# A change to a kernel

A Trainium2 kernel in Tile for eight cores. Each change is traced through the code before it is run; then its result is given, and at the end why.

## The inputs

From the reference program:

~~~python
D_MODEL = 1024
BATCH = 1
SEQ = 512
DEPTH = 1
ATTN_HEADS = 8
ATTN_HEAD_DIM = 64
ATTN_QK = ATTN_HEADS * 2 * ATTN_HEAD_DIM
ATTN_V = ATTN_HEADS * 2 * ATTN_HEAD_DIM
Q_BLOCK = 128
REL_BUCKETS = 32
REL_MAX_DIST = 128
SSM_EXPAND = 2
SSM_INNER = SSM_EXPAND * D_MODEL
SSM_HEAD_DIM = 64
SSM_HEADS = SSM_INNER // SSM_HEAD_DIM
SSM_GROUPS = 8
SSM_HEADS_PER_GROUP = SSM_HEADS // SSM_GROUPS
SSM_STATE = 128
SSM_CONV = 4
SSM_CHUNK = 128
SSM_CONV_DIM = SSM_INNER + 2 * SSM_GROUPS * SSM_STATE
FFN_DIM = ((8 * D_MODEL // 3 + 127) // 128) * 128
FFN_CONV = 3
N_BRANCHES = 2
IN_PROJ_SIZES = (ATTN_QK, ATTN_QK, ATTN_V, SSM_INNER, SSM_CONV_DIM, 2 * SSM_HEADS, N_BRANCHES * D_MODEL)
IN_PROJ_DIM = 2 * ATTN_QK + ATTN_V + SSM_INNER + SSM_CONV_DIM + 2 * SSM_HEADS + N_BRANCHES * D_MODEL
RMS_EPS = 1e-6
kernel_name = "hybrid_diffattn_bissd_convglu"
~~~

The reference program's inputs, by name, type and shape, before any split over the cores:

~~~text
x: bfloat16 [1, 512, 1024]
norm1_w: bfloat16 [1, 1024]
w_in: bfloat16 [1, 1024, 11328]
q_norm_w: bfloat16 [1, 64]
k_norm_w: bfloat16 [1, 64]
rel_bias: bfloat16 [32, 8]
lambda_q1: bfloat16 [1, 64]
lambda_k1: bfloat16 [1, 64]
lambda_q2: bfloat16 [1, 64]
lambda_k2: bfloat16 [1, 64]
subln_w: bfloat16 [1, 128]
w_attn_out: bfloat16 [1, 1024, 1024]
ssm_conv_w: bfloat16 [1, 4, 4096]
ssm_conv_b: bfloat16 [1, 4096]
dt_bias_f: bfloat16 [1, 32]
a_log_f: bfloat16 [1, 32]
dt_bias_b: bfloat16 [1, 32]
a_log_b: bfloat16 [1, 32]
d_skip: bfloat16 [1, 32]
ssm_norm_w: bfloat16 [1, 2048]
w_ssm_out: bfloat16 [1, 2048, 1024]
w_out: bfloat16 [1, 1024, 1024]
norm2_w: bfloat16 [1, 1024]
w_ffn_up: bfloat16 [1, 1024, 5632]
ffn_conv_w: bfloat16 [1, 3, 5632]
ffn_conv_b: bfloat16 [1, 5632]
w_ffn_down: bfloat16 [1, 2816, 1024]
~~~

## The kernel

This version passes the check below. Parts that the changes do not touch are left out, as marked.

~~~python
import heapq
from contextlib import ExitStack
import numpy as np
import ml_dtypes
import concourse.bass as bass
from concourse import mybir
AX = ("core_a", "core_b", "hbm")
FP = mybir.dt.float32
BF = mybir.dt.bfloat16
HF = mybir.dt.float16
ACT = mybir.ActivationFunctionType
ALU = mybir.AluOpType
EPS = 1e-6
LAMBDA_INIT = 0.8 - 0.6 * 1.0
GROUP = [list(range(8))]
def input_shard_spec():
    return {
        "rel_bias": (None, AX),
        "dt_bias_f": (None, AX),
        "dt_bias_b": (None, AX),
        "a_log_f": (None, AX),
        "a_log_b": (None, AX),
# ... lines 23 to 26 left out
def _bucket_onehot():
    d = np.arange(1024) - 511
    n = np.abs(d)
    b = np.minimum(n, 8)
    for t in (12, 16, 23, 32, 46, 64, 91):
        b = b + (n >= t)
    b = b + np.where(d > 0, 16, 0)
    return (np.arange(32)[:, None] == b[None, :]).astype(ml_dtypes.bfloat16)
def _constants():
    i = np.arange(128)
    r, c = i[:, None], i[None, :]
    mats = [r == c, r > c, r < c, r <= c, r >= c, np.ones((128, 128)), (r // 64) == (c // 64)]
    return np.concatenate([np.asarray(m, dtype=np.float32) for m in mats], axis=1).astype(ml_dtypes.bfloat16)
def _run_chains(chains):
    heap = []
    for i, ch in enumerate(chains):
        heap.append((next(ch), i, ch))
    heapq.heapify(heap)
    while heap:
        _, i, ch = heapq.heappop(heap)
        t = next(ch, None)
        if t is not None:
            heapq.heappush(heap, (t, i, ch))
def kernel(tc, ins, outs):
    nc = tc.nc
    out = outs[0]
    pid = nc.partition_id()
    const_d = nc.inline_tensor(_constants(), name="const_mats")
    onehot_d = nc.inline_tensor(_bucket_onehot(), name="bucket_onehot")
    toep_d = nc.dram_tensor("toep_scratch", [128 * 1025], BF)
    w_in = ins["w_in"][0]
    V, A, G, T = nc.vector, nc.scalar, nc.gpsimd, nc.tensor
    with ExitStack() as es:
        P = es.enter_context(tc.sbuf_pool(name="sb", bufs=1))
        W = es.enter_context(tc.sbuf_pool(name="wk", bufs=2))
        PS = es.enter_context(tc.psum_pool(name="ps", bufs=8))
        E = mybir.EngineType
        def psum(name="ps", dtype=FP, shape=None):
            return PS.tile(shape or [128, 512], dtype, name=name, tag="ps")
        def sb(shape, dtype, name, tag=None):
            return P.tile(shape, dtype, name=name, tag=tag or name)
        w1b = sb([128, 1024], BF, "w1b")
        x_sb = sb([128, 4, 1024], BF, "x_sb")
        xv = ins["x"][0].rearrange("(r p) d -> p r d", p=128)
        cm = sb([128, 7, 128], BF, "cm")
        nc.sync.dma_start(out=w1b[:], in_=ins["norm1_w"][0].partition_broadcast(128))
        for r in range(4):
            eng = nc.scalar if r % 2 == 0 else nc.sync
            eng.dma_start(out=x_sb[:, r, :], in_=xv[:, r, :])
        A.preload_act_table_set("natural_log_exp_and_others")
        G.dma_start(out=cm[:], in_=const_d[:, :].rearrange("p (a b) -> p a b", a=7))
        ident, Us, Ub, Vf, Vb, ones, blk = (cm[:, i, :] for i in range(7))
        def wtile(name, n):
            return sb([128, 8, n], BF, name)
        def wcols(dst, off, n):
            nc.sync.dma_start(
                out=dst, in_=w_in[:, bass.ds(off, n)].rearrange("(k p) n -> p k n", p=128)
            )
        wq, wk, wv, wdt = wtile("wq", 128), wtile("wk_", 128), wtile("wv", 128), wtile("wdt", 8)
# ... lines 86 to 117 left out
        G.dma_start(out=tab[:], in_=ins["rel_bias"][:, :])
        oneh_t = sb([128, 1152], BF, "oneh")
        oneh = oneh_t[0:32, 0:1024]
        G.dma_start(out=oneh, in_=onehot_d[:, :])
        G.dma_start(out=vA[0:8, :], in_=scw[:, bass.ds(pid * 256, 256)].rearrange("k (j c) -> k j c", j=2))
# ... lines 123 to 126 left out
        G.dma_start(out=vA[16:18, :], in_=ins["ssm_norm_w"][0].rearrange("(j c) -> j c", j=2))
        G.dma_start(out=vA[18:19, :], in_=ins["subln_w"][:, :])
# ... lines 129 to 138 left out
        G.dma_start(out=cbr[0:1, 0:256], in_=scb[:, bass.ds(pid * 256, 256)])
# ... lines 140 to 145 left out
        def late_vectors():
            yield 21.0
            G.dma_start(out=dsk[:], in_=ins["d_skip"][0].partition_broadcast(128))
            for i, nm in enumerate(("lambda_q1", "lambda_k1", "lambda_q2", "lambda_k2")):
                G.dma_start(out=lamv[:, i, :], in_=ins[nm][0].partition_broadcast(128))
            yield 30.0
            G.dma_start(out=vB[0:8, 0:128], in_=ins["norm2_w"][0].rearrange("(j c) -> j c", j=8))
            G.dma_start(
                out=vB[8:14, 0:352],
                in_=ins["ffn_conv_w"][0].rearrange("k (s c) -> k s c", s=2)[:, :, bass.ds(pid * 352, 352)],
            )
            G.dma_start(
                out=fbr[0:1, :].rearrange("o (s c) -> o s c", s=2),
                in_=ins["ffn_conv_b"].rearrange("o (s c) -> o s c", s=2)[:, :, bass.ds(pid * 352, 352)],
            )
        Wa = sb([128, 8, 1024], BF, "Wa")
        Ws = sb([128, 16, 1024], BF, "Ws")
        for k in range(0, 8, 2):
            nc.sync.dma_start(
                out=Wa[:, k : k + 2, :],
                in_=ins["w_attn_out"][0, k * 128 : k * 128 + 256, :].rearrange("(q p) n -> p q n", p=128),
            )
        for k in range(0, 16, 2):
            nc.sync.dma_start(
                out=Ws[:, k : k + 2, :],
                in_=ins["w_ssm_out"][0, k * 128 : k * 128 + 256, :].rearrange("(q p) n -> p q n", p=128),
            )
        Wo, Wd = [], []
        Wup = sb([128, 8, 704], BF, "Wup", "x_sb")
        wupv = ins["w_ffn_up"][0].rearrange("(k p) (s c) -> p k s c", p=128, s=2)
        for k in range(8):
            nc.sync.dma_start(
                out=Wup[:, k, :].rearrange("p (s c) -> p s c", s=2), in_=wupv[:, k, :, bass.ds(pid * 352, 352)]
            )
        xown = sb([128, 1024], BF, "xown", "w1b")
        def late_weights():
            yield 45.0
            G.memset(xown[64:128], 0.0)
            nc.sync.dma_start(out=xown[0:64], in_=ins["x"][0][bass.ds(pid * 64, 64), :])
            for i, (k0, kn, tg) in enumerate(
                ((0, 1, "wq"), (1, 1, "wk_"), (2, 2, "wBC"), (4, 2, "wx"), (6, 2, "wz"))
            ):
                t = sb([128, kn, 1024], BF, f"Wo{i}", tg)
                nc.sync.dma_start(
                    out=t[:],
                    in_=ins["w_out"][0, k0 * 128 : (k0 + kn) * 128, :].rearrange("(q p) n -> p q n", p=128),
                )
                Wo.extend(t[:, q, :] for q in range(kn))
            Wd01 = sb([128, 2, 1024], BF, "Wd01", "wg")
            nc.sync.dma_start(
                out=Wd01[:], in_=ins["w_ffn_down"][0, 0:256, :].rearrange("(q p) n -> p q n", p=128)
            )
            Wd2 = sb([128, 1024], BF, "Wd2", "wv")
            nc.sync.dma_start(out=Wd2[0:96, :], in_=ins["w_ffn_down"][0, 256:352, :])
            Wd.extend([Wd01[:, 0, :], Wd01[:, 1, :], Wd2[:]])
        def tvec(src, name, cols=1):
            t = sb([128, cols, 32], FP, name)
            pt = psum("pv", BF, [128, cols, 128])
            for c in range(cols):
                T.transpose(pt[:, c, :], src[:, c * 128 : c * 128 + 128], ident)
            V.tensor_copy(t[:], pt[:, :, 0:32])
            return t
        def a2a(dst, src):
            with tc.collective(replica_groups=GROUP, shared_outs=[dst], sems=1) as cc:
                inc = cc.remote_dma_broadcast_einops(
                    dst, src, remote_sem=cc.sems[0], rearrange="R p S f -> S p R f"
                )
                cc.wait_inc(cc.sems[0], inc, acquire=[dst])
        def ag(dst, src):
            with tc.collective(replica_groups=GROUP, shared_outs=[dst], sems=1) as cc:
                inc = cc.remote_dma_broadcast_einops(dst, src, remote_sem=cc.sems[0], repeat="R p f -> S p R f")
                cc.wait_inc(cc.sems[0], inc, acquire=[dst])
        X = {}
        hT = sb([128, 8, 512], HF, "hT")
        ss = sb([128, 4], FP, "ss")
        rst = sb([128, 4], FP, "rst")
        def norm1(r):
            t = 12.0 + 0.95 * r
            yield t
            junk = W.tile([128, 1024], BF, name="junk", bufs=1)
            xn = W.tile([128, 1024], HF, name="xn", bufs=2)
            if r < 3:
                A.activation(junk[:], x_sb[:, r, :], ACT.Square, accum_out=ss[:, r : r + 1])
                V.tensor_tensor(out=xn[:], in0=x_sb[:, r, :], in1=w1b[:], op=ALU.mult)
# ... lines 230 to 235 left out
            A.activation(rst[:, r : r + 1], ss[:, r : r + 1], ACT.Ln, scale=1.0 / 1024, bias=epsc[:, 0:1])
            A.activation(rst[:, r : r + 1], rst[:, r : r + 1], ACT.Exp, scale=-0.5)
            yield t + 1.0
            dr = W.tile([128, 128], HF, name="dr")
            V.tensor_scalar(out=dr[:], in0=ident, scalar1=rst[:, r : r + 1], scalar2=None, op0=ALU.mult)
            pts = []
            for hf in range(2):
# ... lines 243 to 250 left out
        def projT(w, a, n=128):
            p = psum("pp")
            for k in range(8):
                T.matmul(p[0:n, :], w[:, k, a : a + n], hT[:, k, :], start=(k == 0), stop=(k == 7))
            return p
        def bias():
            yield 16.6
            tabb = sb([32, 128], BF, "tabb")
            V.tensor_copy(tabb[:], tab[:].to_broadcast([32, 128]))
            tvb = sb([128, 1152], BF, "tvb")
            for h in range(2):
                p = psum("ptb")
                T.matmul(p[:], tabb[:], oneh[:, h * 512 : h * 512 + 512], start=True, stop=True)
                if h == 0:
                    A.copy(tvb[:, h * 512 : h * 512 + 512], p[:])
                else:
                    V.tensor_copy(tvb[:, h * 512 : h * 512 + 512], p[:])
            td = toep_d[:]
            G.dma_start(out=td.rearrange("(p m) -> p m", m=1025)[:, 0:1024], in_=tvb[:, 0:1024])
            yield 23.0
            X["Bw"] = Bw = sb([128, 896], BF, "Bw")
            G.dma_start(out=Bw[:], in_=td[0 : 128 * 1024].rearrange("(p m) -> p m", m=1024)[:, 127:1023])
        dgA = sb([128, 16, 128], BF, "dgA")
        dgD = sb([128, 2, 128], BF, "dgD")
        conv_cols = {"B": [8, 10, 12, 14], "C": [9, 11, 13, 15], "x0": [0, 2, 4, 6], "x1": [1, 3, 5, 7]}
# ... lines 276 to 316 left out
        def qk(i):
            yield 18.5 + 2.1 * i
            p = projT((wq, wk)[i], 0)
            yield 20.7 + 2.1 * i
            sq = W.tile([128, 512], BF, name="sq")
            A.activation(sq[:], p[:], ACT.Square)
            yield 22.9 + 0.6 * i
            p2 = psum("pn")
            T.matmul(p2[:], blk, sq[:], start=True, stop=True)
            rs = W.tile([128, 512], FP, name="rs")
            A.activation(rs[:], p2[:], ACT.Ln, scale=1.0 / 64, bias=epsc[:, 0:1])
            A.activation(rs[:], rs[:], ACT.Exp, scale=-0.5)
            X[f"qk{i}"] = t = sb([128, 512], HF, f"qk{i}")
            V.scalar_tensor_tensor(
                out=t[:], in0=p[:], scalar=(wqk[:, 0:1] if i == 0 else 1.0), in1=rs[:], op0=ALU.mult, op1=ALU.mult
            )
# ... lines 333 to 361 left out
                op0=ALU.mult, op1=ALU.mult,
            )
        def silu_from(p, name, n=128, tag=None):
            th = W.tile([128, 512], BF, name="th")
            A.activation(th[0:n], p[0:n, :], ACT.Tanh)
            t = sb([128, 512], BF, name, tag)
            V.scalar_tensor_tensor(
                out=t[0:n], in0=th[0:n], scalar=1.0, in1=p[0:n, :], op0=ALU.add, op1=ALU.mult
            )
            return t
        def conv(i):
            nm, w, a, bo = (
                ("B", wBC, 0, 256), ("C", wBC, 128, 384), ("x0", wx, 0, 0), ("x1", wx, 128, 128)
            )[i]
            t = 25.6 + 3.4 * i - (1.3 if i else 0.0)
            yield t
            p = projT(w, a)
            yield t + 2.2
            pad = pads[nm]
            A.copy(pad[:, 2:514], p[:])
            yield t + 4.2
            pc = psum("pc")
            for k in range(4):
                T.matmul(pc[:], dgA[:, conv_cols[nm][k], :], pad[:, k : k + 512], start=(k == 0), stop=False)
            T.matmul(pc[:], cbr[:, bo : bo + 128], one512[:], start=False, stop=True)
            yield t + 5.5
            X[nm] = silu_from(pc, f"cv_{nm}")
        def zproj(j):
            t = 38.6 + 2.1 * j
            yield t
            p = projT(wz, 128 * j)
            yield t + 2.2
            th = W.tile([128, 512], BF, name="th")
            A.activation(th[:], p[:], ACT.Tanh, scale=0.5)
            X[f"z{j}"] = zt = sb([128, 512], BF, f"zs{j}")
            V.scalar_tensor_tensor(out=zt[:], in0=th[:], scalar=1.0, in1=p[:], op0=ALU.add, op1=ALU.mult)
        snd_g = sb([128, 8, 2, 64], BF, "snd_g")
        rcv_g = sb([128, 8, 2, 64], BF, "rcv_g")
        def gates():
            for j in range(2):
                yield 42.8 + 2.1 * j
                p = projT(wg, 128 * j)
                A.activation(snd_g[:, :, j, :], p[:].rearrange("p (s c) -> p s c", s=8), ACT.Tanh, scale=0.5)
            yield 47.5
            A.preload_act_table_set("natural_log_exp_and_others")
            a2a(rcv_g[:].rearrange("p r j c -> p r (j c)"), snd_g[:].rearrange("p r j c -> p r (j c)"))
        snd_o = sb([128, 8, 64], BF, "snd_o")
        rcv_o = sb([128, 8, 64], BF, "rcv_o")
        def attention():
# ... lines 411 to 418 left out
            for i in range(4):
# ... lines 420 to 429 left out
                yield t + 0.6
                lgs = []
                for m in range(2):
                    lg = W.tile([128, 512], FP, name="lg", bufs=3)
                    V.tensor_tensor_reduce(
                        out=lg[:], in0=pp[m][:], in1=Bw[:, 384 - 128 * i : 896 - 128 * i], scale=1.0,
                        scalar=-3.0e38, op0=ALU.add, op1=ALU.max, accum_out=mx[:, i, m : m + 1],
# ... lines 437 to 453 left out
            AT = sb([128, 4, 512], BF, "AT")
# ... lines 455 to 469 left out
            for kb in range(4):
                T.matmul(pO[:], v_sb[:, kb, :], AT[:, kb, :], start=(kb == 0), stop=(kb == 3))
            yield 48.0
            sqo = W.tile([128, 512], BF, name="sq")
            A.activation(sqo[:], pO[:], ACT.Square)
            pn = psum("pn")
            T.matmul(pn[:], ones, sqo[:], start=True, stop=True)
            rs = W.tile([128, 512], FP, name="rs")
            A.activation(rs[:], pn[:], ACT.Ln, scale=1.0 / 128, bias=epsc[:, 0:1])
            A.activation(rs[:], rs[:], ACT.Exp, scale=-0.5)
            V.scalar_tensor_tensor(
# ... lines 481 to 489 left out
        def decays():
# ... lines 491 to 502 left out
            for c in range(4):
                yield 31.0 + 2.0 * c
                pD = psum("pD")
                for d, (lh, m) in enumerate(((Us, Vf), (Ub, Vb))):
                    vd = W.tile([128, 4, 128], BF, name=f"vd{d}")
                    V.tensor_tensor(
                        out=vd[:], in0=m.unsqueeze(1).to_broadcast([128, 4, 128]),
                        in1=da[:, c, d * 4 : d * 4 + 4].unsqueeze(2).to_broadcast([128, 4, 128]), op=ALU.mult,
# ... lines 511 to 514 left out
        S = [sb([128, 4, 256], BF, f"S{d}") for d in range(2)]
# ... lines 516 to 518 left out
        def cb_b():
            yield 34.2
            pcb = psum("pcb", FP, [128, 4, 128])
            BT, CT = X["B"], X["C"]
            for c in range(4):
                T.matmul(
                    pcb[:, c, :], BT[:, c * 128 : c * 128 + 128], CT[:, c * 128 : c * 128 + 128], start=True, stop=True
                )
            for d, m in ((0, Vf), (1, Vb)):
                V.tensor_tensor(
                    out=cbm[d][:], in0=pcb[:], in1=m.unsqueeze(1).to_broadcast([128, 4, 128]), op=ALU.mult
                )
            X["Bs"] = Bs = sb([128, 4, 128], BF, "Bs")
            p = psum("ptB", BF, [128, 4, 128])
            for c in range(4):
                T.transpose(p[:, c, :], BT[:, c * 128 : c * 128 + 128], ident)
            A.copy(Bs[:], p[:])
        def ssd():
# ... lines 537 to 555 left out
            def scaled(eng, dst, w, c):
                eng.tensor_tensor(
                    out=dst, in0=xs[:, c, :].rearrange("p (h q) -> p h q", h=4),
                    in1=w.unsqueeze(2).to_broadcast([128, 4, 64]), op=ALU.mult,
                )
# ... lines 561 to 563 left out
            for c in range(4):
                yield 42.0 + 1.4 * c
                for d in range(2):
                    scaled(V, xdt[d][:, c], dt[:, c, d * 4 : d * 4 + 4], c)
                for d in range(2):
                    M = W.tile([128, 4, 128], BF, name=f"M{d}")
                    V.tensor_tensor(
                        out=M[:], in0=Ds[c][:], in1=cbm[d][:, c, :].unsqueeze(1).to_broadcast([128, 4, 128]),
                        op=ALU.mult,
# ... lines 573 to 579 left out
        def states():
            for i in range(3):
# ... lines 582 to 599 left out
                for d in range(2):
                    c = i + 1 if d == 0 else 2 - i
                    pi = psum("pi", FP, [128, 256])
                    T.matmul(pi[:], X["C"][:, c * 128 : c * 128 + 128], S[d][:, c, :], start=True, stop=True)
                    yi = W.tile([128, 256], BF, name=f"yi{d}")
                    V.tensor_tensor(
                        out=yi[:].rearrange("p (h q) -> p h q", h=4), in0=pi[:].rearrange("p (h q) -> p h q", h=4),
                        in1=(gf if d == 0 else gb)[:, c, :].unsqueeze(2).to_broadcast([128, 4, 64]), op=ALU.mult,
# ... lines 608 to 615 left out
        def ynorm():
            yield 52.0
            pY = X["pY"]
            pn = psum("pn")
            yz = []
            for j in range(2):
                t = sb([128, 512], FP, f"yz{j}")
                V.tensor_tensor(out=t[:], in0=X[f"z{j}"][:], in1=pY[j][:], op=ALU.mult)
                yz.append(t)
                sq = W.tile([128, 512], BF, name="sq")
                A.activation(sq[:], t[:], ACT.Square)
                T.matmul(pn[:], ones, sq[:], start=(j == 0), stop=(j == 1))
            rs = W.tile([128, 512], FP, name="rs")
            A.activation(rs[:], pn[:], ACT.Ln, scale=1.0 / 256, bias=epsc[:, 1:2])
            A.activation(rs[:], rs[:], ACT.Exp, scale=-0.5)
            for j in range(2):
                V.scalar_tensor_tensor(
                    out=snd_y[:, :, j, :], in0=yz[j][:].rearrange("p (s c) -> p s c", s=8), scalar=wsn[:, j : j + 1],
                    in1=rs[:].rearrange("p (s c) -> p s c", s=8), op0=ALU.mult, op1=ALU.mult,
                )
            a2a(rcv_y[:].rearrange("p r j c -> p r (j c)"), snd_y[:].rearrange("p r j c -> p r (j c)"))
        def ffn_consts():
            yield 49.0
            X["vBT"] = vBT = tvec(vB, "vBT", 3)
            X["dgF"] = dgF = [sb([128, 9, 128], BF, f"dgF{s}", ("oneh", "tvb")[s]) for s in range(2)]
            for j in range(3):
                yield 56.0 + j
                for s in range(2):
                    for k in range(3):
                        G.tensor_scalar(
                            out=dgF[s][:, k * 3 + j, :], in0=ident, scalar1=vBT[:, j, 8 + 2 * k + s : 9 + 2 * k + s],
                            scalar2=(0.5 if s == 0 else 1.0), op0=ALU.mult, op1=ALU.mult,
                        )
                if j == 0:
                    V.tensor_scalar(out=fbr[:, 0:352], in0=fbr[:, 0:352], scalar1=0.5, scalar2=None, op0=ALU.mult)
# ... lines 651 to 699 left out
            X["rcv_h"] = rcv_h = sb([128, 8, 8, 64], BF, "rcv_h", "hT")
# ... lines 701 to 708 left out
        def ffn(j):
# ... lines 710 to 712 left out
            for s in range(2):
                yield t + 2.1 * s
                a = 352 * s + 128 * j
                p = psum("pu")
                for k in range(8):
                    T.matmul(
                        p[0:n, :].rearrange("p (r c) -> p r c", r=8), Wup[:, k, a : a + n], X["rcv_h"][:, :, k, :],
                        start=(k == 0), stop=(k == 7),
                    )
                pad = sb([128, 514], BF, f"padf{j}{s}", (("xdt0", "xdt1"), ("xw0", "xw1"), ("yz0", "yz1"))[j][s])
# ... lines 723 to 744 left out
        def down():
# ... lines 746 to 770 left out
            for half in range(2):
# ... lines 772 to 777 left out
                        T.matmul(o, rcv_d[half][:, r, mm, :], ident, start=False, stop=(r == 7))
                A.copy(fin[:, half, :], pf[0:64, :])
                ag(rcv_f[:, half], fin[:, half, :])
                eng = nc.sync if half else nc.scalar
                eng.dma_start(out=ov[:, :, half * 512 : half * 512 + 512], in_=rcv_f[:, half])
        with tc.manual_schedule(engines={E.PE, E.Activation, E.DVE, E.Pool}):
            _run_chains(
                [norm1(r) for r in range(4)]
                + [late_vectors(), late_weights(), bias(), vectors(), qk(0), qk(1), vdt()]
                + [conv(i) for i in range(4)]
                + [zproj(0), zproj(1), gates(), attention(), decays(), cb_b(), ssd(), states(), ynorm()]
                + [ffn_consts(), outproj(), ffn(0), ffn(1), ffn(2), down()]
            )
~~~

## The check

Each version is built for the chip and then run in the instruction-level simulator with its race detector on. The run must end, and the outputs must be finite and agree with the reference within bounds. A version can fail by a data race, a semaphore race, a deadlock, NaN or inf, wrong values, a read of memory that it has not written, or a refusal by the build. The simulator fills memory that was never written with NaN and refuses most reads of bytes that still belong to an earlier tile. Tile gives a tile its slot at its first write; tiles of one tag take their slots in the order in which the code first writes them, while other ready work may be reordered; a deadlock over slots is found when the kernel is built. The race detector takes semaphore waits and drains, with what follows from them, as order. Queue order serves between TensorE's matmuls and transposes, except in the row-tile case below; on another engine it does not order a compute instruction's write after an earlier compute instruction's read, whatever the distance. It also counts as data races, when nothing orders them, two engines on one PSUM bank and 32-partition quadrant, reads included; two matmuls from different row tiles of one tiling mode into one bank and quadrant; and two Pool instructions in which different Q7 cores both read or both write the same 16 partitions, the cores being counted from each operand's start partition. A wait on an engine's compute instruction covers its earlier compute instructions. Most reads of SBUF or PSUM bytes last written under another tensor's name are refused, padding included.

## Change 1, to the kernel above

~~~diff
--- before.py
+++ after.py
@@ -1,4 +1,4 @@
-import heapq
+import re
 from contextlib import ExitStack
 import numpy as np
 import ml_dtypes
@@ -37,16 +37,275 @@
     r, c = i[:, None], i[None, :]
     mats = [r == c, r > c, r < c, r <= c, r >= c, np.ones((128, 128)), (r // 64) == (c // 64)]
     return np.concatenate([np.asarray(m, dtype=np.float32) for m in mats], axis=1).astype(ml_dtypes.bfloat16)
-def _run_chains(chains):
-    heap = []
-    for i, ch in enumerate(chains):
-        heap.append((next(ch), i, ch))
-    heapq.heapify(heap)
-    while heap:
-        _, i, ch = heapq.heappop(heap)
-        t = next(ch, None)
-        if t is not None:
-            heapq.heappush(heap, (t, i, ch))
+class _Ref:
+    def __init__(self, vt, chain, idx):
+        self.vt, self.chain, self.idx = vt, chain, idx
+    def __getitem__(self, key):
+        k = key if isinstance(key, tuple) else (key,)
+        p = k[0] if isinstance(k[0], slice) else slice(None)
+        lo = 0 if p.start is None else p.start
+        hi = self.vt.shape[0] if p.stop is None else p.stop
+        q = slice(lo // 32, -(-hi // 32)) if (lo, hi) != (0, self.vt.shape[0]) else slice(None)
+        return _Ref(self.vt, self.chain + [("get", k)], self.idx[(q,) + k[1:]])
+    def rearrange(self, pattern, **sizes):
+        left, right = (s.strip() for s in pattern.split("->"))
+        toks = lambda s: [g.strip("()").split() for g in re.findall(r"\([^)]*\)|\S+", s)]
+        shape, names = [], []
+        for g, n in zip(toks(left), self.idx.shape):
+            known = 1
+            for a in g:
+                known *= sizes.get(a, 1)
+            for a in g:
+                shape.append(sizes[a] if a in sizes and len(g) > 1 else n // known if len(g) > 1 else n)
+                names.append(a)
+        r = toks(right)
+        idx = self.idx.reshape(shape).transpose([names.index(a) for g in r for a in g])
+        out, i = [], 0
+        for g in r:
+            n = 1
+            for _ in g:
+                n *= idx.shape[i]
+                i += 1
+            out.append(n)
+        return _Ref(self.vt, self.chain + [("rearrange", pattern, sizes)], idx.reshape(out))
+    def unsqueeze(self, d):
+        return _Ref(self.vt, self.chain + [("unsqueeze", d)], np.expand_dims(self.idx, d))
+    def to_broadcast(self, shape):
+        return _Ref(self.vt, self.chain + [("to_broadcast", shape)], self.idx)
+    def real(self):
+        ap = self.vt.tile
+        for c in self.chain:
+            if c[0] == "get":
+                ap = ap[c[1] if len(c[1]) > 1 else c[1][0]]
+            elif c[0] == "rearrange":
+                ap = ap.rearrange(c[1], **c[2])
+            else:
+                ap = getattr(ap, c[0])(c[1])
+        return ap
+class _Tile(_Ref):
+    def __init__(self, shape, dtype, name, tag, make, slots):
+        n = max(1, shape[0] // 32)
+        idx = np.arange(n * int(np.prod(shape[1:]))).reshape([n] + list(shape[1:]))
+        super().__init__(self, [], idx)
+        self.shape, self.dtype, self.name, self.tag, self.make, self.slots = shape, dtype, name, tag, make, slots
+        self.size, self.tile, self.slot, self.uses, self.left = idx.size, None, None, [], 0
+class _Op:
+    def __init__(self, eng, fn, args, kw, cost, outs, ins, order=None):
+        self.eng, self.calls, self.cost, self.outs, self.ins = eng, [(fn, args, kw)], cost, outs, ins
+        self.deps, self.users, self.done, self.bias, self.order = {}, [], None, 0.0, order
+        self.lat, self.asyn, self.hold, self.xfer, self.psums, self.kind = 0.2, False, False, None, [], None
+class _Program:
+    LAT = {"PE": 0.21, "ACT": 0.19, "DVE": 0.12, "POOL": 0.15, "SP": 0.0}
+    def __init__(self):
+        self.ops, self.access, self.tags, self.bias = [], {}, {}, 0.0
+    def record(self, op):
+        same = self.ops[-1] if self.ops else None
+        vt = op.outs[0].vt if op.outs else None
+        if (
+            op.eng == "PE" and same is not None and same.eng == "PE" and same.outs[0].vt is vt
+            and not getattr(same, "closed", False)
+        ):
+            same.calls += op.calls
+            same.cost += op.cost
+            target = same
+        else:
+            op.i = len(self.ops)
+            op.bias = self.bias
+            self.ops.append(op)
+            target = op
+        for ref, w in [(r, True) for r in op.outs] + [(r, False) for r in op.ins]:
+            t = ref.vt
+            mask = np.zeros(t.size, bool)
+            mask[ref.idx.ravel()] = True
+            acc = self.access.setdefault(id(t), [])
+            if not acc:
+                self.first_touch(t, target)
+            for o, ow, om in acc:
+                if o is not target and (w or ow) and not (w and ow and o.asyn and op.asyn) and (om & mask).any():
+                    target.deps[o] = True
+            if w and not op.asyn:
+                acc[:] = [a for a in acc if a[0] is target or (a[2] & ~mask).any()]
+            acc.append((target, w, mask))
+            if target not in t.uses:
+                t.uses.append(target)
+        return target
+    def first_touch(self, t, op):
+        lst = self.tags.setdefault(t.tag, [])
+        lst.append(t)
+        t.prev = lst[-1 - t.slots] if t.slots > 0 and len(lst) > t.slots else None
+    def run(self, t0, order_tags=("SP",)):
+        ops = self.ops
+        for lst in self.tags.values():
+            for t in lst:
+                if t.prev is not None:
+                    for u in t.uses:
+                        for o in t.prev.uses:
+                            if o is not u and o not in u.deps and o.i < u.i:
+                                u.deps[o] = True
+        phase, members, load = [], [], None
+        for o in ops:
+            if o.kind == "load":
+                for m in members:
+                    o.deps.setdefault(m, False)
+                if load is not None:
+                    o.deps.setdefault(load, False)
+                load, members = o, []
+            elif o.kind is not None:
+                members.append(o)
+                o.deps.setdefault(load, False)
+        last = {}
+        for o in ops:
+            if o.order is not None:
+                if o.order in last:
+                    o.deps.setdefault(last[o.order], False)
+                last[o.order] = o
+        for o in ops:
+            for d in o.deps:
+                d.users.append(o)
+        for o in reversed(ops):
+            o.prio = o.cost + o.lat + max((u.prio for u in o.users), default=0.0)
+        for o in ops:
+            o.prio += o.bias
+            o.wait = len(o.deps)
+        psum = [t for t in self.tags.get("ps", [])]
+        for t in psum:
+            t.left = len(t.uses)
+        free = {e: t0 for e in ("PE", "ACT", "DVE", "POOL", "SP")}
+        dma_free = t0
+        slot_free = [t0] * 8
+        ready = [o for o in ops if o.wait == 0]
+        out = []
+        while ready:
+            best = {}
+            ests = []
+            for o in ready:
+                est = free[o.eng]
+                for d, data in o.deps.items():
+                    est = max(est, d.vis if data and (d.eng != o.eng or d.asyn) else d.end)
+                need = [r.vt for r in o.outs if r.vt.tag == "ps" and r.vt.slot is None]
+                if need:
+                    s = min(range(8), key=lambda k: slot_free[k])
+                    if slot_free[s] == float("inf"):
+                        continue
+                    est = max(est, slot_free[s])
+                ests.append((est, o))
+                b = best.get(o.eng)
+                if b is None or est < b:
+                    best[o.eng] = est
+            assert ests, "no psum bank can be given to a ready instruction"
+            eng = min(best, key=lambda e: best[e])
+            est, o = max(
+                ((est, o) for est, o in ests if o.eng == eng and est <= best[eng] + 0.15),
+                key=lambda x: (x[1].prio - 3.0 * (x[0] - best[eng]), -x[1].i),
+            )
+            ready.remove(o)
+            o.start = est
+            for r in o.outs:
+                t = r.vt
+                if t.tag == "ps" and t.slot is None:
+                    t.slot = max(
+                        (k for k in range(8) if slot_free[k] <= est), key=lambda k: slot_free[k]
+                    )
+                    slot_free[t.slot] = float("inf")
+            if o.asyn:
+                o.end = est + o.issue
+                if o.xfer is not None:
+                    begin = max(dma_free, o.end + o.pre)
+                    dma_free = begin + o.xfer
+                    o.vis = dma_free + o.post
+                else:
+                    o.vis = o.end + o.post
+                if o.hold:
+                    o.end = o.vis
+            else:
+                o.end = est + o.cost
+                o.vis = o.end + self.LAT[o.eng]
+            free[o.eng] = o.end
+            out.append(o)
+            for t in o.psums:
+                t.left -= 1
+                t.freeat = max(getattr(t, "freeat", 0.0), o.vis)
+                if t.left == 0:
+                    slot_free[t.slot] = t.freeat
+            for u in o.users:
+                u.wait -= 1
+                if u.wait == 0:
+                    ready.append(u)
+        assert len(out) == len(ops), "cyclic order"
+        return out
+    def emit(self, order):
+        for o in order:
+            for fn, args, kw in o.calls:
+                for r in list(args) + list(kw.values()):
+                    if isinstance(r, _Ref) and r.vt.tile is None:
+                        r.vt.tile = r.vt.make(r.vt)
+                fix = lambda r: r.real() if isinstance(r, _Ref) else r
+                fn(*[fix(a) for a in args], **{k: fix(v) for k, v in kw.items()})
+class _Engine:
+    def __init__(self, prog, name, eng):
+        self._p, self._n, self._e = prog, name, eng
+    def __getattr__(self, fname):
+        fn = getattr(self._e, fname)
+        def call(*args, **kw):
+            kw = dict(kw)
+            extra_r, extra_w = kw.pop("reads", []), kw.pop("writes", [])
+            outs = [kw[k] for k in ("out", "accum_out") if isinstance(kw.get(k), _Ref)]
+            rest = list(args)
+            if "out" not in kw and rest:
+                outs.insert(0, rest.pop(0))
+            elif "out" in kw and not isinstance(kw["out"], _Ref):
+                pass
+            ins = [a for a in rest if isinstance(a, _Ref)]
+            ins += [v for k, v in kw.items() if k not in ("out", "accum_out") and isinstance(v, _Ref)]
+            outs = [o for o in outs if isinstance(o, _Ref)] + extra_w
+            ins += extra_r
+            op = _Op(self._n, fn, args, kw, self._cost(fname, outs, ins, kw), outs, ins)
+            op.asyn = fname == "dma_start"
+            if self._n == "ACT":
+                if fname.startswith("preload"):
+                    op.kind = "load"
+                elif ACT.Ln in args or ACT.Tanh in args:
+                    op.kind = "table"
+            if op.asyn:
+                ref = (outs or ins)[0]
+                quads = ref.idx.shape[0]
+                parts = min(ref.vt.shape[0], quads * 32)
+                row = ref.idx.size // quads * 2
+                run = getattr(self._p, "run_bytes", None) or row
+                op.xfer = parts * row / 330e3 * (2.0 if run < 512 else 1.0)
+                op.issue = {"SP": 0.57, "ACT": 0.57, "POOL": 0.95}[self._n]
+                op.pre, op.post, op.cost = 0.6, 1.6, 2.5 + op.xfer
+                if self._n == "SP":
+                    op.order = "SP"
+                self._p.run_bytes = None
+            op = self._p.record(op)
+            for r in outs + ins:
+                if r.vt.tag == "ps" and r.vt not in op.psums:
+                    op.psums.append(r.vt)
+            return op
+        return call
+    def _cost(self, fname, outs, ins, kw):
+        n = max([int(np.prod(r.idx.shape[1:])) for r in outs[:1]] + [1])
+        if self._n == "PE":
+            return max(n * 0.00047, 0.027) + (0.0 if n > 16 else -0.015)
+        if self._n == "ACT":
+            extra = sum(isinstance(kw.get(k), _Ref) for k in ("scale", "accum_out"))
+            if isinstance(kw.get("bias"), _Ref):
+                extra += 0.5
+            return 1.3 if fname.startswith("preload") else n / 1400 + 0.112 + 0.093 * extra
+        if self._n == "DVE":
+            if fname == "memset":
+                return n / 960 / (1 if n < 64 else 2) + 0.01
+            ps = any(r.vt.tag == "ps" or r.vt.dtype == FP for r in outs + ins)
+            wide = any(c[0] == "to_broadcast" for r in ins for c in r.chain)
+            if fname in ("tensor_tensor", "tensor_copy") and not ps and not wide:
+                return n / 1920 + 0.07
+            return n / 960 + (0.07 if n > 128 else 0.03)
+        if self._n == "POOL":
+            if fname == "tensor_tensor":
+                return n / 700 + 0.2
+            return n / 530 + 0.1 if fname != "memset" else n / 1400 + 0.05
+        return 0.1
 def kernel(tc, ins, outs):
     nc = tc.nc
     out = outs[0]
@@ -55,23 +314,35 @@
     onehot_d = nc.inline_tensor(_bucket_onehot(), name="bucket_onehot")
     toep_d = nc.dram_tensor("toep_scratch", [128 * 1025], BF)
     w_in = ins["w_in"][0]
-    V, A, G, T = nc.vector, nc.scalar, nc.gpsimd, nc.tensor
+    prog = _Program()
+    V, A, G, T, SY = (
+        _Engine(prog, n, e)
+        for n, e in (("DVE", nc.vector), ("ACT", nc.scalar), ("POOL", nc.gpsimd), ("PE", nc.tensor), ("SP", nc.sync))
+    )
     with ExitStack() as es:
         P = es.enter_context(tc.sbuf_pool(name="sb", bufs=1))
-        W = es.enter_context(tc.sbuf_pool(name="wk", bufs=2))
-        PS = es.enter_context(tc.psum_pool(name="ps", bufs=8))
+        PS = es.enter_context(tc.psum_pool(name="ps", bufs=1))
         E = mybir.EngineType
+        def make_ps(t):
+            return PS.tile(t.shape, t.dtype, name=t.name, tag=f"ps{t.slot}")
+        def make_sb(t):
+            return P.tile(t.shape, t.dtype, name=t.name, tag=t.tag)
+        def make_wk(t):
+            k = prog.tags[t.tag].index(t)
+            return P.tile(t.shape, t.dtype, name=t.name, tag=f"{t.tag}_{k % t.slots}")
         def psum(name="ps", dtype=FP, shape=None):
-            return PS.tile(shape or [128, 512], dtype, name=name, tag="ps")
+            return _Tile(shape or [128, 512], dtype, name, "ps", make_ps, 0)
         def sb(shape, dtype, name, tag=None):
-            return P.tile(shape, dtype, name=name, tag=tag or name)
+            return _Tile(shape, dtype, name, tag or name, make_sb, 1)
+        def wtmp(shape, dtype, name, bufs=2):
+            return _Tile(shape, dtype, name, "wk_" + name, make_wk, bufs)
         w1b = sb([128, 1024], BF, "w1b")
         x_sb = sb([128, 4, 1024], BF, "x_sb")
         xv = ins["x"][0].rearrange("(r p) d -> p r d", p=128)
         cm = sb([128, 7, 128], BF, "cm")
-        nc.sync.dma_start(out=w1b[:], in_=ins["norm1_w"][0].partition_broadcast(128))
+        SY.dma_start(out=w1b[:], in_=ins["norm1_w"][0].partition_broadcast(128))
         for r in range(4):
-            eng = nc.scalar if r % 2 == 0 else nc.sync
+            eng = A if r % 2 == 0 else SY
             eng.dma_start(out=x_sb[:, r, :], in_=xv[:, r, :])
         A.preload_act_table_set("natural_log_exp_and_others")
         G.dma_start(out=cm[:], in_=const_d[:, :].rearrange("p (a b) -> p a b", a=7))
@@ -79,7 +350,8 @@
         def wtile(name, n):
             return sb([128, 8, n], BF, name)
         def wcols(dst, off, n):
-            nc.sync.dma_start(
+            prog.run_bytes = 2 * n
+            SY.dma_start(
                 out=dst, in_=w_in[:, bass.ds(off, n)].rearrange("(k p) n -> p k n", p=128)
             )
         wq, wk, wv, wdt = wtile("wq", 128), wtile("wk_", 128), wtile("wv", 128), wtile("wdt", 8)
@@ -158,45 +430,47 @@
                 out=fbr[0:1, :].rearrange("o (s c) -> o s c", s=2),
                 in_=ins["ffn_conv_b"].rearrange("o (s c) -> o s c", s=2)[:, :, bass.ds(pid * 352, 352)],
             )
+        X = {}
         Wa = sb([128, 8, 1024], BF, "Wa")
         Ws = sb([128, 16, 1024], BF, "Ws")
         for k in range(0, 8, 2):
-            nc.sync.dma_start(
+            SY.dma_start(
                 out=Wa[:, k : k + 2, :],
                 in_=ins["w_attn_out"][0, k * 128 : k * 128 + 256, :].rearrange("(q p) n -> p q n", p=128),
             )
         for k in range(0, 16, 2):
-            nc.sync.dma_start(
+            SY.dma_start(
                 out=Ws[:, k : k + 2, :],
                 in_=ins["w_ssm_out"][0, k * 128 : k * 128 + 256, :].rearrange("(q p) n -> p q n", p=128),
             )
         Wo, Wd = [], []
-        Wup = sb([128, 8, 704], BF, "Wup", "x_sb")
-        wupv = ins["w_ffn_up"][0].rearrange("(k p) (s c) -> p k s c", p=128, s=2)
-        for k in range(8):
-            nc.sync.dma_start(
-                out=Wup[:, k, :].rearrange("p (s c) -> p s c", s=2), in_=wupv[:, k, :, bass.ds(pid * 352, 352)]
-            )
         xown = sb([128, 1024], BF, "xown", "w1b")
         def late_weights():
             yield 45.0
+            Wup = sb([128, 8, 704], BF, "Wup", "x_sb")
+            wupv = ins["w_ffn_up"][0].rearrange("(k p) (s c) -> p k s c", p=128, s=2)
+            for k in range(8):
+                SY.dma_start(
+                    out=Wup[:, k, :].rearrange("p (s c) -> p s c", s=2), in_=wupv[:, k, :, bass.ds(pid * 352, 352)]
+                )
+            X["Wup"] = Wup
             G.memset(xown[64:128], 0.0)
-            nc.sync.dma_start(out=xown[0:64], in_=ins["x"][0][bass.ds(pid * 64, 64), :])
+            SY.dma_start(out=xown[0:64], in_=ins["x"][0][bass.ds(pid * 64, 64), :])
             for i, (k0, kn, tg) in enumerate(
                 ((0, 1, "wq"), (1, 1, "wk_"), (2, 2, "wBC"), (4, 2, "wx"), (6, 2, "wz"))
             ):
                 t = sb([128, kn, 1024], BF, f"Wo{i}", tg)
-                nc.sync.dma_start(
+                SY.dma_start(
                     out=t[:],
                     in_=ins["w_out"][0, k0 * 128 : (k0 + kn) * 128, :].rearrange("(q p) n -> p q n", p=128),
                 )
                 Wo.extend(t[:, q, :] for q in range(kn))
             Wd01 = sb([128, 2, 1024], BF, "Wd01", "wg")
-            nc.sync.dma_start(
+            SY.dma_start(
                 out=Wd01[:], in_=ins["w_ffn_down"][0, 0:256, :].rearrange("(q p) n -> p q n", p=128)
             )
             Wd2 = sb([128, 1024], BF, "Wd2", "wv")
-            nc.sync.dma_start(out=Wd2[0:96, :], in_=ins["w_ffn_down"][0, 256:352, :])
+            SY.dma_start(out=Wd2[0:96, :], in_=ins["w_ffn_down"][0, 256:352, :])
             Wd.extend([Wd01[:, 0, :], Wd01[:, 1, :], Wd2[:]])
         def tvec(src, name, cols=1):
             t = sb([128, cols, 32], FP, name)
@@ -205,25 +479,33 @@
                 T.transpose(pt[:, c, :], src[:, c * 128 : c * 128 + 128], ident)
             V.tensor_copy(t[:], pt[:, :, 0:32])
             return t
+        def exchange(fn, dst, src):
+            op = _Op("POOL", fn, (dst, src), {}, 0.0, [dst], [src])
+            op.asyn, op.hold, op.issue, op.pre, op.post = True, True, 0.1, 0.4, 0.35
+            op.xfer = dst.idx.size // dst.idx.shape[0] * dst.vt.shape[0] * 2 / 360e3
+            op.cost = op.xfer + 1.0
+            prog.record(op)
+        def a2a_now(dst, src):
+            with tc.collective(replica_groups=GROUP, shared_outs=[dst], sems=1) as cc:
+                inc = cc.remote_dma_broadcast_einops(dst, src, remote_sem=cc.sems[0], rearrange="R p S f -> S p R f")
+                cc.wait_inc(cc.sems[0], inc, acquire=[dst])
         def a2a(dst, src):
-            with tc.collective(replica_groups=GROUP, shared_outs=[dst], sems=1) as cc:
-                inc = cc.remote_dma_broadcast_einops(
-                    dst, src, remote_sem=cc.sems[0], rearrange="R p S f -> S p R f"
-                )
-                cc.wait_inc(cc.sems[0], inc, acquire=[dst])
-        def ag(dst, src):
+            exchange(a2a_now, dst, src)
+        def ag_now(dst, src):
             with tc.collective(replica_groups=GROUP, shared_outs=[dst], sems=1) as cc:
                 inc = cc.remote_dma_broadcast_einops(dst, src, remote_sem=cc.sems[0], repeat="R p f -> S p R f")
                 cc.wait_inc(cc.sems[0], inc, acquire=[dst])
-        X = {}
+        def ag(dst, src):
+            exchange(ag_now, dst, src)
+        toep_v = _Tile([128, 1024], BF, "toep", "toep", None, 1)
         hT = sb([128, 8, 512], HF, "hT")
         ss = sb([128, 4], FP, "ss")
         rst = sb([128, 4], FP, "rst")
         def norm1(r):
             t = 12.0 + 0.95 * r
             yield t
-            junk = W.tile([128, 1024], BF, name="junk", bufs=1)
-            xn = W.tile([128, 1024], HF, name="xn", bufs=2)
+            junk = wtmp([128, 1024], BF, name="junk", bufs=1)
+            xn = wtmp([128, 1024], HF, name="xn", bufs=2)
             if r < 3:
                 A.activation(junk[:], x_sb[:, r, :], ACT.Square, accum_out=ss[:, r : r + 1])
                 V.tensor_tensor(out=xn[:], in0=x_sb[:, r, :], in1=w1b[:], op=ALU.mult)
@@ -236,7 +518,7 @@
             A.activation(rst[:, r : r + 1], ss[:, r : r + 1], ACT.Ln, scale=1.0 / 1024, bias=epsc[:, 0:1])
             A.activation(rst[:, r : r + 1], rst[:, r : r + 1], ACT.Exp, scale=-0.5)
             yield t + 1.0
-            dr = W.tile([128, 128], HF, name="dr")
+            dr = wtmp([128, 128], HF, name="dr")
             V.tensor_scalar(out=dr[:], in0=ident, scalar1=rst[:, r : r + 1], scalar2=None, op0=ALU.mult)
             pts = []
             for hf in range(2):
@@ -266,10 +548,12 @@
                 else:
                     V.tensor_copy(tvb[:, h * 512 : h * 512 + 512], p[:])
             td = toep_d[:]
-            G.dma_start(out=td.rearrange("(p m) -> p m", m=1025)[:, 0:1024], in_=tvb[:, 0:1024])
+            G.dma_start(
+                out=td.rearrange("(p m) -> p m", m=1025)[:, 0:1024], in_=tvb[:, 0:1024], writes=[toep_v]
+            )
             yield 23.0
             X["Bw"] = Bw = sb([128, 896], BF, "Bw")
-            G.dma_start(out=Bw[:], in_=td[0 : 128 * 1024].rearrange("(p m) -> p m", m=1024)[:, 127:1023])
+            G.dma_start(out=Bw[:], in_=td[0 : 128 * 1024].rearrange("(p m) -> p m", m=1024)[:, 127:1023], reads=[toep_v])
         dgA = sb([128, 16, 128], BF, "dgA")
         dgD = sb([128, 2, 128], BF, "dgD")
         conv_cols = {"B": [8, 10, 12, 14], "C": [9, 11, 13, 15], "x0": [0, 2, 4, 6], "x1": [1, 3, 5, 7]}
@@ -318,12 +602,12 @@
             yield 18.5 + 2.1 * i
             p = projT((wq, wk)[i], 0)
             yield 20.7 + 2.1 * i
-            sq = W.tile([128, 512], BF, name="sq")
+            sq = wtmp([128, 512], BF, name="sq")
             A.activation(sq[:], p[:], ACT.Square)
             yield 22.9 + 0.6 * i
             p2 = psum("pn")
             T.matmul(p2[:], blk, sq[:], start=True, stop=True)
-            rs = W.tile([128, 512], FP, name="rs")
+            rs = wtmp([128, 512], FP, name="rs")
             A.activation(rs[:], p2[:], ACT.Ln, scale=1.0 / 64, bias=epsc[:, 0:1])
             A.activation(rs[:], rs[:], ACT.Exp, scale=-0.5)
             X[f"qk{i}"] = t = sb([128, 512], HF, f"qk{i}")
@@ -362,7 +646,7 @@
                 op0=ALU.mult, op1=ALU.mult,
             )
         def silu_from(p, name, n=128, tag=None):
-            th = W.tile([128, 512], BF, name="th")
+            th = wtmp([128, 512], BF, name="th")
             A.activation(th[0:n], p[0:n, :], ACT.Tanh)
             t = sb([128, 512], BF, name, tag)
             V.scalar_tensor_tensor(
@@ -386,12 +670,15 @@
             T.matmul(pc[:], cbr[:, bo : bo + 128], one512[:], start=False, stop=True)
             yield t + 5.5
             X[nm] = silu_from(pc, f"cv_{nm}")
+        def phase(name):
+            yield 0
+            A.preload_act_table_set(name)
         def zproj(j):
             t = 38.6 + 2.1 * j
             yield t
             p = projT(wz, 128 * j)
             yield t + 2.2
-            th = W.tile([128, 512], BF, name="th")
+            th = wtmp([128, 512], BF, name="th")
             A.activation(th[:], p[:], ACT.Tanh, scale=0.5)
             X[f"z{j}"] = zt = sb([128, 512], BF, f"zs{j}")
             V.scalar_tensor_tensor(out=zt[:], in0=th[:], scalar=1.0, in1=p[:], op0=ALU.add, op1=ALU.mult)
@@ -430,7 +717,7 @@
                 yield t + 0.6
                 lgs = []
                 for m in range(2):
-                    lg = W.tile([128, 512], FP, name="lg", bufs=3)
+                    lg = wtmp([128, 512], FP, name="lg", bufs=3)
                     V.tensor_tensor_reduce(
                         out=lg[:], in0=pp[m][:], in1=Bw[:, 384 - 128 * i : 896 - 128 * i], scale=1.0,
                         scalar=-3.0e38, op0=ALU.add, op1=ALU.max, accum_out=mx[:, i, m : m + 1],
@@ -470,11 +757,11 @@
             for kb in range(4):
                 T.matmul(pO[:], v_sb[:, kb, :], AT[:, kb, :], start=(kb == 0), stop=(kb == 3))
             yield 48.0
-            sqo = W.tile([128, 512], BF, name="sq")
+            sqo = wtmp([128, 512], BF, name="sq")
             A.activation(sqo[:], pO[:], ACT.Square)
             pn = psum("pn")
             T.matmul(pn[:], ones, sqo[:], start=True, stop=True)
-            rs = W.tile([128, 512], FP, name="rs")
+            rs = wtmp([128, 512], FP, name="rs")
             A.activation(rs[:], pn[:], ACT.Ln, scale=1.0 / 128, bias=epsc[:, 0:1])
             A.activation(rs[:], rs[:], ACT.Exp, scale=-0.5)
             V.scalar_tensor_tensor(
@@ -504,7 +791,7 @@
                 yield 31.0 + 2.0 * c
                 pD = psum("pD")
                 for d, (lh, m) in enumerate(((Us, Vf), (Ub, Vb))):
-                    vd = W.tile([128, 4, 128], BF, name=f"vd{d}")
+                    vd = wtmp([128, 4, 128], BF, name=f"vd{d}")
                     V.tensor_tensor(
                         out=vd[:], in0=m.unsqueeze(1).to_broadcast([128, 4, 128]),
                         in1=da[:, c, d * 4 : d * 4 + 4].unsqueeze(2).to_broadcast([128, 4, 128]), op=ALU.mult,
@@ -566,7 +853,7 @@
                 for d in range(2):
                     scaled(V, xdt[d][:, c], dt[:, c, d * 4 : d * 4 + 4], c)
                 for d in range(2):
-                    M = W.tile([128, 4, 128], BF, name=f"M{d}")
+                    M = wtmp([128, 4, 128], BF, name=f"M{d}")
                     V.tensor_tensor(
                         out=M[:], in0=Ds[c][:], in1=cbm[d][:, c, :].unsqueeze(1).to_broadcast([128, 4, 128]),
                         op=ALU.mult,
@@ -601,7 +888,7 @@
                     c = i + 1 if d == 0 else 2 - i
                     pi = psum("pi", FP, [128, 256])
                     T.matmul(pi[:], X["C"][:, c * 128 : c * 128 + 128], S[d][:, c, :], start=True, stop=True)
-                    yi = W.tile([128, 256], BF, name=f"yi{d}")
+                    yi = wtmp([128, 256], BF, name=f"yi{d}")
                     V.tensor_tensor(
                         out=yi[:].rearrange("p (h q) -> p h q", h=4), in0=pi[:].rearrange("p (h q) -> p h q", h=4),
                         in1=(gf if d == 0 else gb)[:, c, :].unsqueeze(2).to_broadcast([128, 4, 64]), op=ALU.mult,
@@ -622,10 +909,10 @@
                 t = sb([128, 512], FP, f"yz{j}")
                 V.tensor_tensor(out=t[:], in0=X[f"z{j}"][:], in1=pY[j][:], op=ALU.mult)
                 yz.append(t)
-                sq = W.tile([128, 512], BF, name="sq")
+                sq = wtmp([128, 512], BF, name="sq")
                 A.activation(sq[:], t[:], ACT.Square)
                 T.matmul(pn[:], ones, sq[:], start=(j == 0), stop=(j == 1))
-            rs = W.tile([128, 512], FP, name="rs")
+            rs = wtmp([128, 512], FP, name="rs")
             A.activation(rs[:], pn[:], ACT.Ln, scale=1.0 / 256, bias=epsc[:, 1:2])
             A.activation(rs[:], rs[:], ACT.Exp, scale=-0.5)
             for j in range(2):
@@ -716,7 +1003,7 @@
                 p = psum("pu")
                 for k in range(8):
                     T.matmul(
-                        p[0:n, :].rearrange("p (r c) -> p r c", r=8), Wup[:, k, a : a + n], X["rcv_h"][:, :, k, :],
+                        p[0:n, :].rearrange("p (r c) -> p r c", r=8), X["Wup"][:, k, a : a + n], X["rcv_h"][:, :, k, :],
                         start=(k == 0), stop=(k == 7),
                     )
                 pad = sb([128, 514], BF, f"padf{j}{s}", (("xdt0", "xdt1"), ("xw0", "xw1"), ("yz0", "yz1"))[j][s])
@@ -778,13 +1065,16 @@
                         T.matmul(o, rcv_d[half][:, r, mm, :], ident, start=False, stop=(r == 7))
                 A.copy(fin[:, half, :], pf[0:64, :])
                 ag(rcv_f[:, half], fin[:, half, :])
-                eng = nc.sync if half else nc.scalar
+                eng = SY if half else A
                 eng.dma_start(out=ov[:, :, half * 512 : half * 512 + 512], in_=rcv_f[:, half])
+        chains = [late_vectors(), bias()] + [norm1(r) for r in range(4)]
+        chains += [vectors(), qk(0), qk(1), vdt(), phase("exp_and_others")]
+        chains += [conv(i) for i in range(4)]
+        chains += [decays(), cb_b(), zproj(0), zproj(1), gates(), ssd(), states(), attention(), ffn_consts()]
+        chains += [late_weights(), ynorm(), outproj(), ffn(0), ffn(1), ffn(2), down()]
+        for chain in chains:
+            for _ in chain:
+                pass
+        order = prog.run(8.7)
         with tc.manual_schedule(engines={E.PE, E.Activation, E.DVE, E.Pool}):
-            _run_chains(
-                [norm1(r) for r in range(4)]
-                + [late_vectors(), late_weights(), bias(), vectors(), qk(0), qk(1), vdt()]
-                + [conv(i) for i in range(4)]
-                + [zproj(0), zproj(1), gates(), attention(), decays(), cb_b(), ssd(), states(), ynorm()]
-                + [ffn_consts(), outproj(), ffn(0), ffn(1), ffn(2), down()]
-            )
+            prog.emit(order)
~~~

### Trace

1. The hunks, in order.
   - `heapq` becomes `re`. `_run_chains` is replaced by `_Ref`, `_Tile`, `_Op`, `_Program` and `_Engine`, a recorder and list scheduler.
   - `V, A, G, T, SY` become recording proxies. The PSUM pool goes from 8 bufs on one tag to tags `ps0`..`ps7` with 1 buf each. Pool W becomes `wk_<name>_<k>` tags in P.
   - `nc.sync` loads become `SY`.
   - `Wup` (tag `x_sb`) moves into `late_weights` and is passed as `X["Wup"]`. `X` is created earlier.
   - `a2a` and `ag` become recorded operations.
   - `toep_v` is a stand-in tile that orders the DRAM scratch.
   - `W.tile` becomes `wtmp`, and `phase` is new.
   - The chains are drained one after another, then `prog.run(8.7)` orders the operations and `emit` issues them.

2. Recording keeps reads and writes. `outs` takes `out`, `accum_out` or the first positional argument; `ins` takes the rest, including `bias`, `scale`, `scalar` and `scalar1`. For `A.activation(junk[:], x_sb[:, r, :], ACT.Square, accum_out=ss[...])` the outs are `ss` and `junk`, and the in is `x_sb`. For `A.preload_act_table_set("...")` the popped string is removed by `outs = [o for o in outs if isinstance(o, _Ref)]`. No operand is lost.

3. Can the masks miss an overlap? Partitions are coarsened to 32. `vA[16:18, :]` gives `slice(0, 1)`; `p[0:96, :]` gives `slice(0, 3)`; `oneh[:, 0:512]` on the ref `oneh_t[0:32, 0:1024]` keeps its one quadrant, since the first index is a full slice. Coarsening only adds dependencies. `snd_g[:, :, j, :]` and `rearrange("p r j c -> p r (j c)")` index exact columns: j=0 and j=1 both meet the later exchange's mask. `tab[:].to_broadcast` keeps the base mask.

4. Can pruning lose an edge? `acc[:] = [a for a in acc if a[0] is target or (a[2] & ~mask).any()]` drops accesses fully covered by a synchronous write. That write already received an edge to each of them, because `w` is true, so order follows transitively. DMA writes do not prune. Two DMA writes get no mutual edge, but a later reader meets both masks unless a synchronous write has covered them. For `vB[0:8, ...]` and `vB[8:14, ...]`, `tvec` depends on both.

5. Merging: consecutive PE calls into one tile become one `_Op`, for example the eight of `projT`. The merged op is always `ops[-1]`, so any access found belongs to itself or an earlier op. Edges point backward and no cycle can arise. In `decays`, a V call separates the d=0 and d=1 matmuls, so they do not merge; the lines that write `pD` are left out.

6. Disjoint columns of one PSUM bank have no edge. Could reordering let a start clear another group's bits? The Trainium skill's PSUM page says a first matmul clears the whole bank's bits over the written quadrants, so an open partial sum in other columns would be overwritten. In printed code, `pcb` has four single-matmul groups, each start and stop, merged in order; `pc` and `pO` write full width each time, so the masks overlap. `pn` in `ynorm` is full width too, so j=1 follows j=0. The flags for `pY` and `pf` are in left-out lines and cannot be tested here.

7. PSUM slots. `slot` is given at the first scheduled write and set to infinity until `t.left == 0`. Each call adds every PSUM operand's tile to `op.psums`, and `t.left = len(t.uses)` counts the same ops once each. A tile emitted under `ps3` therefore starts after all uses of the previous `ps3` tile have been emitted. With one buf per tag, the first-write order equals emission order. Eight one-bank tags make eight 2 KiB banks, as before. If all eight were held and only bank-seeking ops were ready, `assert ests` would fire; the printed live set (two `pY`, `pO`, a few temporaries) is below eight, though priorities make a full count impractical.

8. SBUF tags. For `sq`, slots=2: tile 0 goes to `wk_sq_0`, tile 1 to `wk_sq_1`, tile 2 to `wk_sq_0` with `prev = lst[-3]`, which is tile 0. Every use of tile 2 gets edges to tile 0's uses with `o.i < u.i`. `lg` with bufs=3 cycles over 0, 1, 2, and `junk` stays on 0. The rule skips an old use recorded after the new tile's use, so recording order matters.

9. Does recording order put each old tile's uses first? `Wup` on `x_sb` and `xown` on `w1b` are first touched in `late_weights`, after `norm1`. Had `Wup` stayed at the top, its write would precede the reads of `x_sb`; the move removes that. `Wo` on `wq`, `wk_`, `wBC`, `wx`, `wz`, and `Wd` on `wg`, `wv`, come after `qk`, `vdt`, `conv`, `zproj` and `gates`. `dgF` on `oneh` and `tvb` comes after `bias`; `rcv_h` on `hT` comes after the projections; `padf` on `xdt`, `xw`, `yz` comes after `ssd`, `states` and `ynorm`. All printed pairs are in order.

10. Dictionary entries: `X["B"]` and `X["C"]` are set by `conv` before `cb_b`; `z0`, `z1` before `ynorm`; `Bw` in `bias` before `attention`; `Wo` and `Wup` before `outproj` and `ffn`. Each generator is drained fully, so no name is missing in printed lines.

11. DRAM scratch: `writes=[toep_v]` on the store and `reads=[toep_v]` on the reload are popped from the keywords, so `make=None` is never called in `emit`. The reload has an edge to the store and is emitted after it, so Tile sees the DRAM write first and adds the wait.

12. Exchanges: `a2a_now` runs during `emit` with real APs, and it opens `tc.collective` with one semaphore and waits on `inc`, as removed `a2a` did. The edge to `src` writers places it after, for example, both Tanh writes of `snd_g`. No semaphore is newly shared. The order is computed from the same data for every core, so all cores agree on exchange order.

13. Tables: Ln and Tanh ops carry edges to the surrounding loads. The first load precedes them, so `load` is not None. The activation page places exp and tanh in `exp_and_others`, and exp and ln in the natural-log set, so Exp in either phase is served.

14. Synchronisation after emission still comes from Tile, which sees real instructions; the row-tile case apart, a changed order alone adds no unordered access among the accesses that Tile sees. The `SP` chain preserves load order, and `Wup`'s wait for `x_sb` concerns only operations emitted earlier, so no printed slot cycle exists. `real()` replays `get`, `rearrange`, `unsqueeze` and `to_broadcast`, which cover all printed methods.

15. Weighing: no fault follows from the printed lines. The riskiest new access is `Wup` written over `x_sb`; it closes by its first touch in `late_weights` and the edges of `if o is not u and o not in u.deps and o.i < u.i`. Residual risk lies in unseen PSUM groups with disjoint columns and in bank exhaustion. The forecast is a pass.

Verdict before the run: it passes the check (chance of passing: 75 in 100).

### Result

The version passed the check.

## Why change 1 passed

A near version deadlocked:

~~~text
concourse.bass_interp.DeadlockException: Deadlock detected!
Tile pS_840 (needed by I-841, InstMatmult from kernel.py::243) is waiting for a slot of tag 'ps2' of pool 'ps' (bufs=1); all of that tag's slots are held by pY0_680.
If the tiles on a line above must be live at the same time, raise bufs= for their tag or give some of them another tag.
Core 0, ins I-843, InstMatmult from kernel.py::243 deadlocked waiting for instruction I-841, InstMatmult from kernel.py::243 to start in instruction I-843
Core 0, ins I-845, InstCustomDveAnt from kernel.py::243 deadlocked waiting for instruction I-841, InstMatmult from kernel.py::243 to complete in instruction I-845
[cut]
~~~

From that version to this one:

~~~diff
--- before.py
+++ after.py
@@ -124,5 +124,5 @@
                 if o is not target and (w or ow) and not (w and ow and o.asyn and op.asyn) and (om & mask).any():
                     target.deps[o] = True
-            if w:
+            if w and not op.asyn:
                 acc[:] = [a for a in acc if a[0] is target or (a[2] & ~mask).any()]
             acc.append((target, w, mask))
@@ -1078,3 +1078,3 @@
         order = prog.run(8.7)
         with tc.manual_schedule(engines={E.PE, E.Activation, E.DVE, E.Pool}):
-            prog.emit(prog.ops)
+            prog.emit(order)
~~~

The place most likely to break is the PSUM slot. `psum` tiles now go to eight one-buffer tags `ps0`..`ps7`, and the tag is chosen by `run`: `t.slot` is set when the scheduler places the first write, and the slot returns only when `t.left == 0`. That choice is valid in the order in which `run` placed the operations; in another order it need not be. `prog.emit(order)` issues in exactly that order, so every use of a bank's old tile is written before the new tile's first write.

The near version called `prog.emit(prog.ops)`: slots computed for one order, instructions written in recording order. Its message says a tile needed by I-841, an `InstMatmult`, waits for tag `ps2` while `pY0_680` holds it. `run` gives a bank to one tile at a time, so it placed the new tile after the last use of that `pY` tile, or the `pY` tile after the last use of the new one; in recording order the new tile's first write falls while `pY0_680` is still live. With one buffer and in-order engines nothing frees it.

The other differing line, `if w and not op.asyn:`, keeps earlier accesses listed after a DMA write. DMA writes get no edge to each other, so dropping a covered earlier DMA write would lose it for later readers. The message shows nothing about this line; its separate effect is not run.

The deciding rule, one slot per tag held until its tile's uses have finished, comes from the message and the code.

On a chip. No chip run of this version is shown, and a pass in the simulator leaves that open.

The trace in hindsight. The forecast was right. Step 7 decided it: slots released at `t.left == 0` and emission in scheduled order.

Step 4 is true: in this version DMA writes do not prune, so a later reader meets every DMA write that its mask overlaps, unless a synchronous write has since covered it. Step 12 is wrong in saying that `a2a_now` "waits on `inc`": `cc.wait_inc` here executes nothing and holds no engine; it declares the coming count, and this core's later accesses to the `acquire=[dst]` buffer wait for it. The removed `a2a` made the same call, so the verdict does not change. Step 9's claim about recording order holds for printed pairs.

Step 7's "the printed live set ... is below eight" was a guess, as it admits. Step 6 left the `pY` and `pf` flags to unseen lines, and step 5 those of `pD`. The pass settles bank exhaustion and these flags for the simulator.

To carry over. When a scheduler assigns one-buffer PSUM tags from a computed order, check that the instructions are emitted in that same order and that a bank is reassigned only after its old tile's last use.
